# A change to a kernel

A Trainium2 kernel in Tile. Each change is traced through the code before it is run; then its result is given, and at the end why.

## The inputs

From the reference program:

~~~python
D_MODEL = 1024
BATCH = 1
SEQ = 1024
DEPTH = 1
DEC_BATCH = 8
DEC_SEQ = 4
PAST_LEN = 2048
PAGE_SIZE = 128
D_MIX = D_MODEL
N_ATTN_HEADS = 8
HEAD_DIM = 64
ATTN_WIDTH = N_ATTN_HEADS * HEAD_DIM
CONV_CH = D_MIX - ATTN_WIDTH
CONV_W = 3
D_FF = 2816
D_PROJ = 3 * ATTN_WIDTH + N_ATTN_HEADS + 3 * CONV_CH
Q_BLOCK = 128
EPS = 1e-6
FORGET_BIAS_LO = 2.0
FORGET_BIAS_HI = 10.0
kernel_name = 'hymba_fox_shortconv_macaron_step'
_drawn_inputs = setup_inputs
def setup_inputs(seed: int = 0) -> dict:
    key = jax.random.key(seed)
    ks = jax.random.split(key, 24)
    n_pages = PAST_LEN // PAGE_SIZE
    n_used = DEC_BATCH * n_pages
    n_pool = n_used + n_used // 4
    f32 = jnp.float32
    def nrm(k, shape, scale):
        return jax.random.normal(k, shape, f32) * scale
    def gain(k, n):
        return 1.0 + 0.02 * jax.random.normal(k, (DEPTH, n), f32)
    head_bias = jnp.linspace(FORGET_BIAS_LO, FORGET_BIAS_HI, N_ATTN_HEADS, dtype=f32)
    page_table = jax.random.permutation(ks[0], n_pool)[:n_used].reshape(DEC_BATCH, n_pages).astype(jnp.int32)
    return {
        'x_prompt': nrm(ks[1], (BATCH, SEQ, D_MODEL), 1.0),
        'x_sample': nrm(ks[2], (DEC_BATCH, DEC_SEQ, D_MODEL), 1.0),
        'cache_k': nrm(ks[3], (DEPTH, n_pool, PAGE_SIZE, N_ATTN_HEADS, HEAD_DIM), 1.0),
        'cache_v': nrm(ks[4], (DEPTH, n_pool, PAGE_SIZE, N_ATTN_HEADS, HEAD_DIM), 1.0),
        'cache_logf': jax.nn.log_sigmoid(head_bias + jax.random.normal(ks[5], (DEPTH, n_pool, PAGE_SIZE, N_ATTN_HEADS), f32)),
        'state_conv': nrm(ks[6], (DEPTH, DEC_BATCH, CONV_W - 1, CONV_CH), 1.0),
        'page_table': page_table,
        'g_ffn1': gain(ks[7], D_MODEL),
        'w1_ffn1': nrm(ks[8], (DEPTH, D_MODEL, D_FF), D_MODEL ** -0.5),
        'w3_ffn1': nrm(ks[9], (DEPTH, D_MODEL, D_FF), D_MODEL ** -0.5),
        'w2_ffn1': nrm(ks[10], (DEPTH, D_FF, D_MODEL), D_FF ** -0.5),
        'g_mix': gain(ks[11], D_MODEL),
        'w_in': nrm(ks[12], (DEPTH, D_MODEL, D_PROJ), D_MODEL ** -0.5),
        'b_f': head_bias + 0.3 * jax.random.normal(ks[13], (DEPTH, N_ATTN_HEADS), f32),
        'conv_w': nrm(ks[14], (DEPTH, CONV_W, CONV_CH), CONV_W ** -0.5),
        'g_attn_out': gain(ks[15], ATTN_WIDTH),
        'g_conv_out': gain(ks[16], CONV_CH),
        'w_out': nrm(ks[17], (DEPTH, D_MIX, D_MODEL), D_MIX ** -0.5),
        'g_ffn2': gain(ks[18], D_MODEL),
        'w1_ffn2': nrm(ks[19], (DEPTH, D_MODEL, D_FF), D_MODEL ** -0.5),
        'w3_ffn2': nrm(ks[20], (DEPTH, D_MODEL, D_FF), D_MODEL ** -0.5),
        'w2_ffn2': nrm(ks[21], (DEPTH, D_FF, D_MODEL), D_FF ** -0.5),
        'g_final': 1.0 + 0.02 * jax.random.normal(ks[22], (D_MODEL,), f32),
    }
def setup_inputs(seed=0):
    import zlib
    import numpy as np
    out = dict(_drawn_inputs(seed))
    spreads = {}
    factors = {'g_ffn1': 4.656, 'g_attn_out': 5.795, 'g_conv_out': 5.691, 'g_ffn2': 8.0, 'g_final': 2.822}
    for name, (base, spread) in spreads.items():
        noise = np.random.default_rng([zlib.crc32(name.encode()), seed]).standard_normal(out[name].shape)
        drawn = base * np.exp(spread * noise) if base else spread * noise
        out[name] = __import__('jax').numpy.asarray(drawn.astype(out[name].dtype))
    for name, factor in factors.items():
        out[name] = (out[name] * factor).astype(out[name].dtype)
    return out
~~~

## The kernel

This version passes the check below. Parts that the changes do not touch are left out, as marked.

~~~python
import math
from contextlib import ExitStack, nullcontext
import concourse.bass as bass
import concourse.tile as tile
from concourse import mybir
from concourse._compat import with_exitstack
F32 = mybir.dt.float32
F32R = mybir.dt.float32r
BF16 = mybir.dt.bfloat16
I32 = mybir.dt.int32
AF = mybir.ActivationFunctionType
ALU = mybir.AluOpType
AX = mybir.AxisListType
PSUM = bass.MemoryType.PSUM
DRAM = bass.MemoryType.DRAM
P = 128
D = 1024
KD = 8
FF = 2816
NF = FF // P
SEQ = 1024
NS = 32
NB = 8
NT = 4
H = 8
HD = 64
NHP = 4
TOK = SEQ + NS
CH = 264
NCH = 4
MC = 352
NMC = 3
PAGES = 16
PAST = PAGES * P
# ... lines 35 to 45 left out
C_BD = 256
C_SELQ = 768
C_MASKN = 776
C_ONEH = 840
C_SELH = 904
C_N = 1032
G_F1, G_MIX, G_F2, G_FIN, G_AT, G_CO, CW = 0, 8, 16, 24, 32, 36, 40
PRM_N = 52
class Step:
# ... lines 55 to 57 left out
        self.io = ios
        self.after = None
        self.turn = 0
        self.nrs = 2
    def load(self, src, n):
        raw = self.wp.tile([P, n], F32, tag="wraw", bufs=3, name="wraw")
# ... lines 64 to 66 left out
    def split(self, x, n):
        nc = self.nc
        self.turn = (self.turn + 1) % 8
        wp = self.wps[self.turn * len(self.wps) // 8]
        wh = wp.tile([P, n], F32R, tag="wh", bufs=4, name="wh")
        nc.scalar.copy(wh, x)
        wl = wp.tile([P, n], F32R, tag="wl", bufs=4, name="wl")
        nc.vector.tensor_sub(wl, x, wh)
        return wh, wl
    def weight(self, src, n, m=P):
        raw = self.load(src, n)
# ... lines 78 to 85 left out
        nc.tensor.matmul(ps, w[0], x[0], start=start, stop=False)
        nc.tensor.matmul(ps, w[0], x[1], start=False, stop=False)
        nc.tensor.matmul(ps, w[1], x[0], start=False, stop=stop)
    def dot(self, ps, ws, xs, start=True, stop=True):
# ... lines 90 to 93 left out
        return self.ps.tile([P, 512], F32, tag="g", bufs=8, name="ps")[:, :n]
# ... lines 95 to 109 left out
        nc.tensor.matmul(ps, self.ones_r, ah, start=True, stop=False)
        nc.tensor.matmul(ps, self.ones_r, al, start=False, stop=True)
# ... lines 112 to 135 left out
        nc.tensor.matmul(ps, self.ones_r, ah, start=True, stop=False)
        nc.tensor.matmul(ps, self.ones_r, al, start=False, stop=True)
# ... lines 138 to 140 left out
        nc.scalar.activation(rs, ps, AF.Sqrt, bias=self.eps, scale=1.0 / n)
        nc.vector.reciprocal(rs, rs)
        return rs
    def norm(self, ts, col, n, ps=None, short=True, then=None):
        ps = self.bank() if ps is None else ps
# ... lines 146 to 150 left out
        for i, t in enumerate(ts):
            for k in range(4):
                c = col + 4 * i + k
                self.scale(t[:, k, :], t[:, k, :], self.prm[:, c:c + 1], rs)
                if then and k % 2:
                    then(i, k - 1)
    def scale(self, t, x, g, rs):
        self.nc.vector.scalar_tensor_tensor(t, x, g, rs, ALU.mult, ALU.mult)
    def parts(self, hi, lo, x):
        self.nc.scalar.copy(hi, x)
        self.nc.vector.tensor_sub(lo, x, hi)
    def op_tile(self, i):
        return self.opp[i].tile([P, 4, CH], F32R, tag=f"op{i}", bufs=1, name=f"op{i}")
    def op_parts(self, pair, blk, x):
        hi, lo = self.op_tile(14 * pair + 2 * blk), self.op_tile(14 * pair + 2 * blk + 1)
        self.parts(hi, lo, x)
        return [(hi[:, k, :], lo[:, k, :]) for k in range(4)]
    def halves(self, pair, half, top, bot, ops):
        if half == 0:
# ... lines 170 to 175 left out
    def plain_part(self, tiles, ops):
        hi, lo = tiles
        self.parts(hi, lo, self.x1[0])
        ops["B12"] = [(hi[:, k, :], lo[:, k, :]) for k in range(4)]
# ... lines 180 to 193 left out
    def wtiles(self, name, x, w):
        wh, wl = self.split(x, 512)
        w[name] = [(wh[:, i:i + P], wl[:, i:i + P]) for i in range(0, 512, P)]
    def small(self, tag, bufs=2):
        return self.tmp.tile([P, CH], F32, tag=tag, bufs=bufs, name=tag)
    def plain(self, w1, w3, fs, p, ops, h_d, between=None):
        nc = self.nc
        ws = []
        for n, f in enumerate(fs):
# ... lines 203 to 207 left out
            ws.append(w)
            if n == 0 and between:
                between()
        for half in range(2):
            b = (("B11", "B21"), ("B12", "B22"))[half]
            for f, w in zip(fs, ws):
                pg, pu = self.bank(), self.bank()
                self.dot(pg, w["A11"] + w["A12"], ops[b[0]] + ops[b[1]])
                s = self.small(f"s{half}")
# ... lines 217 to 220 left out
                nc.gpsimd.dma_start(h_d[2 * p + half][:, f, :], t)
    def blocked(self, w1, w3, f, pairs, ops, h_d):
# ... lines 223 to 245 left out
        for n, p in order:
# ... lines 247 to 251 left out
            if n == 0:
                z["m1"] = small("m1")
                nc.scalar.copy(z["m1"], ps)
            elif n == 1:
                z["s0"] = small("s0")
                nc.vector.tensor_add(z["s0"], ps, z["m1"])
                nc.scalar.activation(z["s0"], z["s0"], AF.Silu)
# ... lines 259 to 261 left out
            elif n == 3:
                z["m5"] = small("m5")
                nc.scalar.copy(z["m5"], ps)
# ... lines 265 to 275 left out
            else:
                t = small("t")
                nc.vector.tensor_add(t, ps, z["u2"])
                nc.vector.tensor_mul(t, t, z["s0"])
# ... lines 280 to 286 left out
    def down(self, w2, h_d, hp, x_of, done, sections, hb, ends=False):
        nc = self.nc
        xs, accs, sums, sqs, late = {}, {}, {}, {}, []
        def final(c):
            if c in sums:
                nc.tensor.matmul(sums[c], self.ones, sqs[c], start=False, stop=True)
# ... lines 293 to 297 left out
        before = {}
        for n, (cs, f0, f1) in enumerate(sections):
# ... lines 300 to 311 left out
            for c in cs:
                hs[c] = []
                for f in range(f0, f1, 2):
                    u = used % hb
                    p, b = (hp[0], n0) if u < n0 else (hp[1], hb - n0)
                    h = p.tile([P, 2, 2, CH], F32R, tag="h", bufs=b, name="h")
                    used += 1
                    raw = h[:, 1].bitcast(F32)
# ... lines 320 to 322 left out
                    with self.tc.issue_after(tie) if tie else nullcontext():
                        ins[c] = nc.sync.dma_start(raw, h_d[c][:, f:f + 2, :]).ins
                    j += 1
                    self.parts(h[:, 0], h[:, 1], raw)
                    hs[c] += [(h[:, 0, i, :], h[:, 1, i, :]) for i in range(2)]
            live = j
            for d in range(KD):
                if d:
                    self.after = ins[cs[0]] if d < 2 else None
# ... lines 332 to 335 left out
                for c in cs:
# ... lines 337 to 339 left out
                    if late and d % 4 == 0 and c == cs[-1]:
# ... lines 341 to 346 left out
                    nc.vector.scalar_tensor_tensor(x, o, 0.5, x, ALU.mult, ALU.add)
                    if f1 < NF:
                        continue
                    if ends and end:
                        if d == 0:
                            sums[c] = self.bank()
                        else:
                            nc.tensor.matmul(sums[c], self.ones, sqs[c], start=d == 1, stop=False)
# ... lines 355 to 360 left out
                    if d == KD - 1:
                        late.append(c)
        for c in late:
            final(c)
@with_exitstack
def kernel_body(ctx: ExitStack, tc: tile.TileContext, io: dict):
    nc = tc.nc
    K = Step(tc, io)
    cp = ctx.enter_context(tc.tile_pool(name="cp", bufs=1, side="left"))
    K.wp = ctx.enter_context(tc.tile_pool(name="wp", bufs=1, side="left"))
    es_w = ExitStack()
    dp = ctx.enter_context(tc.tile_pool(name="dp", bufs=1, space=DRAM))
    def pool(es, name, side="right", **kw):
        return es.enter_context(tc.tile_pool(name=name, bufs=1, side=side, reuse_waits="tile", **kw))
    cst = cp.tile([P, C_N], F32, name="cst")
    prm = K.prm = cp.tile([P, PRM_N], F32, name="prm")
    bf = cp.tile([H, 1], F32, name="bf")
    ones = K.ones = cp.tile([P, P], F32, name="ones")
    K.ones_r = cp.tile([P, P], F32R, name="ones_r")
    K.eps = cp.tile([P, 1], F32, name="eps")
# ... lines 381 to 389 stand in the diff
    h2_d = [dp.tile([P, NF, CH], F32, name=f"h2_d{c}") for c in range(NCH)]
    qk_d = {(kind, t): [dp.tile([P, SEQ], F32, name=f"{kind}{j}_d{t}") for j in range(2)]
            for kind in "qk" for t in range(NHP)}
    v_d = [dp.tile([P, SEQ], F32, name=f"v_d{t}") for t in range(NHP)]
    co_d = [dp.tile([P, TOK], F32, name=f"co_d{t}") for t in range(4)]
    at_d = [dp.tile([P, TOK], F32, name=f"at_d{t}") for t in range(NHP)]
    qx_d = dp.tile([H, 4, SEQ], F32, name="qx_d")
    kx_d = dp.tile([H, 4, SEQ], F32, name="kx_d")
    K.wps = [K.wp, pool(es_w, "wp2", "left")]
    es_ps = ExitStack()
    K.ps = pool(es_ps, "ps1", space=PSUM)
    es_l, es_r = ExitStack(), ExitStack()
    K.opp = [pool(es_l, "op_l", "left")] * 14 + [pool(es_r, "op_r")] * 14
    K.tmp = pool(es_r, "t1")
    xp = pool(es_r, "x1")
    ops = [{}, {}]
    def first(c):
        ts = [xp.tile([P, 4, CH], F32, tag="x", bufs=4, name="x") for _ in range(2)]
        for i, t in enumerate(ts):
            if c == 0:
                for d in (0, 2):
                    nc.sync.dma_start(t[:, d:d + 2, :], io["xT"][c, :, 4 * i + d:4 * i + d + 2, :])
            else:
                nc.sync.dma_start(t, io["xT"][c, :, 4 * i:4 * i + 4, :])
        if c == 0:
            nc.gpsimd.dma_start(prm, io["prm"])
            nc.vector.memset(ones, 1.0)
            nc.vector.memset(K.eps, EPS)
            nc.scalar.activation(K.small("m5"), K.eps.broadcast_to([P, CH]), AF.Sqrt)
            nc.scalar.copy(K.ones_r, ones)
        if c == 0:
            hl = [[K.op_tile(2 * i + j) for j in range(2)] for i in range(2)]
            def then(i, k):
                K.parts(*(t[:, k:k + 2] for t in hl[i]), ts[i][:, k:k + 2])
            K.norm(ts, G_F1, D, short=False, then=then)
            K.x0 = ts
            for (hi, lo), name in zip(hl, ("B11", "B21")):
                ops[0][name] = [(hi[:, k, :], lo[:, k, :]) for k in range(4)]
            return
        K.norm(ts, G_F1, D, short=c < 2)
        K.halves(c // 2, c % 2, *ts, ops[c // 2])
    def second():
        first(1)
        K.plain_part([K.op_tile(24), K.op_tile(25)], ops[0])
    w1, w3 = io["w1a"], io["w3a"]
    first(0)
    K.plain(w1, w3, (0, 1), 0, ops[0], h1_d, second)
    K.blocks(0, ops[0])
    K.plain(w1, w3, (2,), 0, ops[0], h1_d)
    first(2)
    K.plain(w1, w3, (3,), 0, ops[0], h1_d)
    K.plain(w1, w3, (4,), 0, ops[0], h1_d)
    first(3)
    K.plain(w1, w3, (5,), 0, ops[0], h1_d)
# ... lines 444 to 449 stand in the diff
    es_l.close()
    es_r.close()
    es_x = ExitStack()
    xpool = pool(es_x, "xh", "right")
    XH = xpool.tile([P, KD, TOK], F32R, name="XH")
    XL = xpool.tile([P, KD, TOK], F32R, name="XL")
    with ExitStack() as es:
        hp = [pool(es, "h1", "left"), pool(es, "h1b", "left")]
        xp = pool(es, "x2")
        K.tmp = pool(es, "t2")
        def x_in(c):
            x = xp.tile([P, KD, CH], F32, tag="x", bufs=2, name="x")
            nc.sync.dma_start(x, io["xT"][c])
            return x
        def done1(c, x, ps):
            nc.gpsimd.dma_start(x_d[c], x)
            rs = K.rstd(ps, D)
            cs = slice(c * CH, (c + 1) * CH)
            for k0 in range(0, KD, 4):
                for d in range(k0, k0 + 4):
                    K.scale(x[:, d, :], x[:, d, :], gain(G_MIX, d), rs)
                K.parts(XH[:, k0:k0 + 4, cs], XL[:, k0:k0 + 4, cs], x[:, k0:k0 + 4, :])
        K.nrs = 1
        K.down(io["w2a"], h1_d, hp, x_in, done1, DOWN1, 16, False)
    es_ps.close()
    es_w.close()
    K.wps = [K.wp]
    with ExitStack() as es:
        smp = pool(es, "smp", "left")
        mix = pool(es, "mix", "left")
        pg = es.enter_context(tc.tile_pool(name="pg", bufs=3, space=PSUM, reuse_waits="tile"))
        psc = es.enter_context(tc.tile_pool(name="psc", bufs=2, space=PSUM, reuse_waits="tile"))
        ppv = es.enter_context(tc.tile_pool(name="ppv", bufs=1, space=PSUM, reuse_waits="tile"))
        ptr = es.enter_context(tc.tile_pool(name="ptr", bufs=2, space=PSUM, reuse_waits="tile"))
        pt = mix.tile([P, NB * PAGES], I32, name="pt")
        nc.sync.dma_start(pt, io["pt"].rearrange("b s -> (b s)").rearrange("(o n) -> o n", o=1)
                          .broadcast_to([P, NB * PAGES]))
        ptl = mix.tile([P, 2, PAGES], I32, name="ptl")
        for b in range(NB):
            nc.sync.dma_start(ptl[32 * (b % 4):32 * (b % 4) + 32, b // 4, :],
                              io["pt"][b:b + 1, :].broadcast_to([32, PAGES]))
        cin = mix.tile([P, 2], I32, name="cin")
        nc.sync.dma_start(cin, io["cin"])
# ... lines 493 to 513 stand in the diff
            K.dot(ps, ws, [(XH[:, k, cs], XL[:, k, cs]) for k in range(KD)])
            return ps
        def cols(c):
            return slice(c * MC, min((c + 1) * MC, SEQ)), min(MC, SEQ - c * MC)
        def proj(i, kind, t):
            ws = K.weight(io["w_in"][i], D)
            for c in range(NMC):
                ps = win(ws, c)
                cs, n = cols(c)
                hi = mix.tile([P, MC], F32R, tag="cg", bufs=3, name="zh")
                lo = mix.tile([P, MC], F32R, tag="zl", bufs=2, name="zl")
                if kind == "q":
                    nc.scalar.activation(hi, ps, AF.Copy, scale=0.125)
                    nc.vector.scalar_tensor_tensor(lo, ps, 0.125, hi, ALU.mult, ALU.subtract)
# ... lines 528 to 537 stand in the diff
                    nc.scalar.copy(hi, st)
                    nc.vector.tensor_sub(lo, st, hi)
                    nc.sync.dma_start(io["ko"][t, :, c * MC:(c + 1) * MC], st)
                    if c == NMC - 1:
                        nc.vector.tensor_copy(KS[:, t, :], st[:, n:MC])
                for dst, z in zip(qk_d[kind, t], (hi, lo)):
                    nc.sync.dma_start(dst[:, cs], z[:, :n].bitcast(F32))
                yield
        ext = mix.tile([P, 2, 2, NS], F32, name="ext")
        cq = mix.tile([P, 2], F32, name="cq")
        bN = mix.tile([P, 2, NS], F32, name="bN")
        def forget(other):
            raw = K.load(io["w_fl"], KD * H).rearrange("p (k h) -> p k h", h=H)
            wf = K.wp.tile([P, 512], F32R, tag="wh", bufs=4, name="wf")[:, :KD * (32 + H)]
            nc.vector.memset(wf.bitcast(F32), 0.0)
            wf = wf.rearrange("p (k m) -> p k m", k=KD)
            nc.scalar.copy(wf[:, :, :H], raw)
            nc.vector.tensor_sub(wf[:, :, 32:], raw, wf[:, :, :H])
            z = mix.tile([P, TOK], F32, tag="U", bufs=1, name="z")
            for c in range(NMC):
                if c == NMC - 1:
                    other()
                ps = pg.tile([P, 512], F32, tag="pg", name="pg")[:, :MC]
                cs = slice(c * MC, (c + 1) * MC)
                for k in range(KD):
                    for j, X in enumerate((XH, XL)):
                        nc.tensor.matmul(ps[:32 + H], wf[:, k, :], X[:, k, cs], start=k + j == 0,
                                         stop=k + j == KD)
                nc.scalar.activation(z[:H, cs], ps[:H], AF.Identity, bias=bf)
                nc.vector.tensor_add(z[:H, cs], ps[32:32 + H], z[:H, cs])
            zt = mix.tile([P, 9, H], F32, name="zt")
            nc.gpsimd.memset(zt, 0.0)
            pz = ptr.tile([P, 512], F32, tag="tr", name="pz")
            pzv = pz[:, 0:72].rearrange("p (j h) -> p j h", h=H)
            for j in range(9):
                n = min(P, TOK - j * P)
                nc.tensor.transpose(pzv[:n, j, :], z[:H, j * P:j * P + n], ident[:H, :H])
            nc.vector.tensor_copy(zt[:, 0:8, :], pzv[:, 0:8, :])
            nc.vector.tensor_copy(zt[:NS, 8, :], pzv[:NS, 8, :])
            zf = zt.rearrange("p j h -> p (j h)")
            e = mix.tile([P, 72], F32, name="e")
            s2 = mix.tile([P, 72], F32, name="s2")
            pl = mix.tile([P, 72], F32, name="pl")
            lf = mix.tile([P, 9, H], F32, name="lf")
            nc.scalar.activation(e, zf, AF.Abs)
            nc.scalar.activation(e, e, AF.Exp, scale=-1.0)
            nc.vector.tensor_scalar(s2, e, 2.0, None, ALU.add)
# ... lines 585 to 587 left out
            nc.vector.tensor_scalar(pl, s2, 1.0 / 19, None, ALU.mult)
            for n in range(17, 2, -2):
                nc.vector.scalar_tensor_tensor(pl, pl, 1.0 / n, s2, ALU.add, ALU.mult)
            nc.vector.scalar_tensor_tensor(pl, pl, 1.0, e, ALU.add, ALU.mult)
            nc.vector.tensor_scalar(zf, zf, 0.0, None, ALU.min)
            nc.vector.scalar_tensor_tensor(lf.rearrange("p j h -> p (j h)"), pl, -2.0, zf,
                                           ALU.mult, ALU.add)
            nc.sync.dma_start(io["fo"][0:SEQ, :].rearrange("(j p) h -> p j h", p=P), lf[:, 0:8, :])
            nc.sync.dma_start(io["fo"][SEQ:TOK, :], lf[:NS, 8, :])
            LF = mix.tile([P, TOK], F32, tag="U", bufs=1, name="LF")
            for j0 in range(0, 9, 4):
                pl2 = ptr.tile([P, 512], F32, tag="tr", name="pl2")
                w = 0
                for j in range(j0, min(j0 + 4, 9)):
                    n = min(P, TOK - j * P)
                    nc.tensor.transpose(pl2[:H, w:w + n], lf[:n, j, :], ident[:n, :n])
                    w += n
                nc.scalar.copy(LF[:H, j0 * P:j0 * P + w], pl2[:H, :w])
            T1 = smp.tile([P, PAST + P], F32, tag="S", bufs=1, name="T1")
            T2 = smp.tile([P, PAST + P], F32, tag="B", bufs=1, name="T2")
            C, CHI = T1[:H, 0:SEQ], T1[:H, SEQ:2 * SEQ]
            CLO, CN = T2[:H, 0:SEQ], T2[:H, SEQ:2 * SEQ]
            nc.vector.memset(CN, 1.0)
            nc.vector.tensor_tensor_scan(C, CN, LF[:H, 0:SEQ], zero[:H], ALU.mult, ALU.add)
            for r in range(2):
                nc.sync.dma_start(qx_d[:, r, :], CN)
                nc.sync.dma_start(kx_d[:, 2 + r, :], CN)
            nc.scalar.copy(CHI.bitcast(F32R), C)
            nc.vector.tensor_sub(CLO.bitcast(F32R), C, CHI)
            nc.sync.dma_start(qx_d[:, 2, :], CHI)
            nc.sync.dma_start(qx_d[:, 3, :], CLO)
            nc.vector.tensor_scalar(C, CHI, -1.0, None, ALU.mult)
            nc.vector.tensor_scalar(CN, CLO, -1.0, None, ALU.mult)
            nc.sync.dma_start(kx_d[:, 0, :], C)
            nc.sync.dma_start(kx_d[:, 1, :], CN)
            cn = mix.tile([P, NB, NT], F32, name="cn")
            LS = LF[:H, SEQ:TOK].rearrange("h (b t) -> h b t", t=NT)
# ... lines 625 to 639 stand in the diff
        qs = [proj(t, "q", t) for t in range(NHP)]
        forget(lambda: next(qs[0]))
        for g in qs:
            for _ in g:
# ... lines 644 to 660 stand in the diff
                        raw[:, s, :], src[bass.ds(page, 1)].rearrange("o p c -> p (o c)")))
# ... lines 662 to 688 stand in the diff
            for i in range(4):
                R = smp.tile([P, 4, P], F32, tag="R", bufs=4, name="R")
                for s in range(4):
# ... lines 692 to 794 stand in the diff
                cw = [prm[:, CW + 4 * i + t:CW + 4 * i + t + 1] for i in range(3)]
                U = mix.tile([P, TOK], F32, tag="U", bufs=1, name="U")
                E_ = mix.tile([P, NB, 2 + NT], F32, tag="E", bufs=2, name="E")
                nc.vector.memset(U[:, 0:2], 0.0)
                nc.sync.dma_start(E_[:, :, 0:2], io["state"][t])
                ws = K.weight(io["w_in"][16 + t], D)
                cg = []
                for c in range(NMC):
                    ps = win(ws, c)
                    g_ = mix.tile([P, MC], F32, tag="cg", bufs=3, name="cg")
                    nc.scalar.copy(g_, ps)
                    cg.append(g_)
                    yield
                ws = K.weight(io["w_in"][20 + t], D)
                for c in range(NMC):
                    ps = win(ws, c)
                    cs, n = cols(c)
                    nc.vector.tensor_mul(U[:, 2 + cs.start:2 + cs.stop], ps[:, :n], cg[c][:, :n])
                    if n < MC:
                        nc.vector.tensor_mul(E_[:, :, 2:], ps[:, n:].rearrange("p (b t) -> p b t", t=NT),
                                             cg[c][:, n:].rearrange("p (b t) -> p b t", t=NT))
                    yield
                q.dma_start(io["cpo"][t], U[:, SEQ:SEQ + 2])
                q.dma_start(io["cso"][t], E_[:, :, NT:])
                ys = []
                for c in range(NMC):
                    cs, n = cols(c)
                    y = mix.tile([P, MC], F32, tag="cg", bufs=3, name="y")
                    src = [U[:, i + cs.start:i + cs.stop] for i in range(3)]
                    nc.scalar.activation(y[:, :n], src[0], AF.Copy, scale=cw[0])
                    for i in (1, 2):
                        nc.vector.scalar_tensor_tensor(y[:, :n], src[i], cw[i], y[:, :n], ALU.mult, ALU.add)
                    if n < MC:
                        ye = y[:, n:].rearrange("p (b t) -> p b t", t=NT)
                        nc.scalar.activation(ye, E_[:, :, 0:NT], AF.Copy, scale=cw[0])
                        for i in (1, 2):
                            nc.vector.scalar_tensor_tensor(ye, E_[:, :, i:i + NT], cw[i], ye,
                                                           ALU.mult, ALU.add)
                    ys.append(y)
                ws = K.weight(io["w_in"][12 + t], D)
                for c in range(NMC):
                    ps = win(ws, c)
                    st = mix.tile([P, MC], F32, tag="st", bufs=3, name="st")
                    nc.vector.tensor_mul(st, ps, ys[c])
                    q.dma_start(co_d[t][:, c * MC:(c + 1) * MC], st)
                    yield
        def values():
            for t in range(NHP):
                ws = K.weight(io["w_in"][8 + t], D)
                for c in range(NMC):
                    ps = win(ws, c)
                    cs, n = cols(c)
                    st = mix.tile([P, MC], F32, tag="st", bufs=3, name="st")
                    nc.scalar.copy(st, ps)
                    nc.sync.dma_start(v_d[t][:, cs], st[:, :n])
                    nc.sync.dma_start(io["vo"][t, :, c * MC:(c + 1) * MC], st)
                    if n < MC:
                        nc.vector.tensor_copy(VT[:, t, :], st[:, n:MC])
                    yield
            vnew()
        def chain(*gs):
            for g_ in gs:
                yield from g_
        A = chain(sample(0), sample(1))
        due = 0.0
        for work, rate in ((chain(*(proj(NHP + t, "k", t) for t in range(NHP))), RK),
                           (values(), RV), (conv(), RC)):
            for _ in work:
                due += rate
                while due >= 1:
# ... lines 865 to 869 left out
    for t in range(NHP):
        nc.gpsimd.dma_start(at_d[t][:, SEQ:TOK], atS[:, t, :])
# ... lines 872 to 874 left out
    with ExitStack() as es:
        ap_ = pool(es, "ap", "left")
        ptr = pool(es, "ptr2", space=PSUM)
        ppv = pool(es, "ppv2", space=PSUM)
        pss = pool(es, "pss", space=PSUM)
        RX = HD + 4
        K.tmp = ap_
        def conv_norm(c, co, ps=None):
            cs = slice(c * CH, (c + 1) * CH)
            for t in range(4):
                nc.sync.dma_start(co[:, t, :], co_d[t][:, cs])
            K.norm([co], G_CO, 512, ps, short=c < 3)
            hi, lo = (opc.tile([P, 4, CH], F32R, tag=f"op{14 + 4 * c + j}", bufs=1, name="opc")
                      for j in range(2))
            K.parts(hi, lo, co)
            xo[c] = [(hi[:, k, :], lo[:, k, :]) for k in range(4)]
        def load_v(hp):
            vt = ap_.tile([P, SEQ], F32, tag="vt", bufs=1, name="vt")
            nc.sync.dma_start(vt, v_d[hp])
            V = ap_.tile([P, 8, 2, HD], F32R, tag="V", bufs=2, name="V")
            VF = ap_.tile([P, 8, HD], F32, tag="VF", bufs=2, name="VF")
            for j0 in range(0, 8, 4):
                pt_ = ptr.tile([P, 512], F32, tag="tr", bufs=2, name="ptv")
                for j in range(4):
                    nc.tensor.transpose(pt_[:, j * P:(j + 1) * P],
                                        vt[:, (j0 + j) * P:(j0 + j + 1) * P], ident)
                pv_ = pt_.rearrange("p (j a d) -> p j a d", j=4, a=2)
                nc.scalar.copy(V[:, j0:j0 + 4, 0, :], pv_[:, :, 0, :])
                nc.vector.tensor_sub(V[:, j0:j0 + 4, 1, :], pv_[:, :, 0, :], V[:, j0:j0 + 4, 0, :])
                nc.scalar.copy(VF[:, j0:j0 + 4, :], pv_[:, :, 1, :])
            return V, VF
        def load_qk(h):
            hp, pr = h // 2, slice(HD * (h % 2), HD * (h % 2) + HD)
            KA, KB, QA, QB = (ap_.tile([P, SEQ], F32R, tag=n, bufs=2, name=n)
                              for n in ("KA", "KB", "QA", "QB"))
            (qh, ql), (kh, kl) = qk_d["q", hp], qk_d["k", hp]
            for dst, src in ((KA[:HD], kh[pr, :]), (KA[HD:], kh[pr, :]),
                             (QA[:HD], qh[pr, :]), (QA[HD:], ql[pr, :]),
                             (KB[:HD], kl[pr, :]), (KB[HD:RX], kx_d[h]),
                             (QB[:HD], qh[pr, :]), (QB[HD:RX], qx_d[h])):
                ins = nc.sync.dma_start(dst.bitcast(F32), src)
# ... lines 916 to 918 left out
        def logits(h, i):
            KA, KB, QA, QB = qk[h]
            nk = (i + 1) * P
            qs = slice(i * P, (i + 1) * P)
            S = pss.tile([P, SEQ], F32, tag="S", bufs=2, name="S")
            for k0 in range(0, nk, 512):
                k1 = min(k0 + 512, nk)
                last = k1 == nk
                nc.tensor.matmul(S[:, k0:k1], QA[:, qs], KA[:, k0:k1], start=True, stop=False)
                nc.tensor.matmul(S[:, k0:k1], QB[:RX, qs], KB[:RX, k0:k1], start=False, stop=not last)
                if last:
                    nc.tensor.matmul(S[:, nk - P:nk], idb, diag, start=False, stop=True)
            nm = ap_.tile([P, 1], F32, tag="nm", bufs=4, name="nm")
            nc.vector.tensor_reduce(nm, S[:, :nk], AX.X, ALU.max, negate=True)
            Pr = ap_.tile([P, SEQ], F32, tag="Pr", bufs=PRB, name="Pr")
            sm = ap_.tile([P, 1], F32, tag="sm", bufs=4, name="sm")
            nc.scalar.activation(Pr[:, :nk], S[:, :nk], AF.Exp, bias=nm, accum_out=sm)
            nc.vector.reciprocal(sm, sm)
            nc.vector.tensor_scalar(Pr[:, :nk], Pr[:, :nk], sm, None, ALU.mult)
            return Pr
        def flip(h, i, Pr, pt2):
            c0 = P * (i % 2)
            for j0 in range(0, i + 1, 4):
                n = min(4, i + 1 - j0)
                pt_ = ptr.tile([P, 512], F32, tag="tr", bufs=2, name="ptp")
                for j in range(n):
                    nc.tensor.transpose(pt_[:, j * P:(j + 1) * P],
                                        Pr[:, (j0 + j) * P:(j0 + j + 1) * P], ident)
                pv_ = pt_[:, :n * P].rearrange("p (j q) -> p j q", q=P)
                hi = pt2[0][:, j0:j0 + n, c0:c0 + P]
                nc.scalar.copy(hi, pv_)
                if h not in NATIVE:
                    nc.vector.tensor_sub(pt2[1][:, j0:j0 + n, c0:c0 + P], pv_, hi)
        def weigh(h, m, pt2):
            V, VF = vs[h // 2]
            pr = slice(HD * (h % 2), HD * (h % 2) + HD)
            O = ppv.tile([P, 512], F32, tag="pv", bufs=2, name="O")
            nj = 2 * m + 2
            for j in range(nj):
                c0 = P if j == nj - 1 else 0
                if h in NATIVE:
                    nc.tensor.matmul(O[:HD, c0:256], VF[:, j, :], pt2[0][:, j, c0:], start=j == 0,
# ... lines 961 to 966 left out
            if h in NATIVE:
                nc.scalar.copy(at[pr], O[:HD, :256])
            else:
                nc.scalar.copy(at[pr], O[HD:, :256])
                nc.vector.tensor_add(at[pr], O[:HD, :256], at[pr])
            nc.sync.dma_start(at_d[h // 2][pr, 256 * m:256 * m + 256], at[pr])
        qk, vs, prs, pts = {}, {}, {}, {}
        blocks = [(h, 2 * m + j) for h in range(H) for m in range(4) for j in range(2)]
        qk[0] = load_qk(0)
        def ahead(n):
            if n < len(blocks):
                h, i = blocks[n]
                prs[n] = logits(h, i)
                if n % 8 == 0 and h + 1 < H:
# ... lines 981 to 985 left out
        for n, (h, i) in enumerate(blocks):
# ... lines 987 to 994 left out
            if n in CONV_AT:
                conv_norm(n == CONV_AT[1], ap_.tile([P, 4, CH], F32, tag="co", bufs=1, name="co"),
                          ppv.tile([P, 512], F32, tag="pv", bufs=2, name="pco")[:, :CH])
# ... lines 998 to 1001 left out
    K.ps = pool(es_ps, "ps2", space=PSUM)
# ... lines 1003 to 1010 left out
        ps, bufs = (xp0, 2) if c == 0 else (xp, 6)
        return [ps.tile([P, 4, CH], F32, tag="x", bufs=bufs, name="x") for _ in range(2)]
    with ExitStack() as es:
# ... lines 1014 to 1016 left out
        def attn_norm(c):
            cs = slice(c * CH, (c + 1) * CH)
            a = op_l.tile([P, 4, CH], F32, tag=f"op{4 + c}", bufs=1, name="a")
            for t in range(NHP):
                nc.sync.dma_start(a[:, t, :], at_d[t][:, cs])
            K.norm([a], G_AT, 512, short=c < 2)
            hi, lo = (K.op_tile((16, 20, 24, 8)[c] + j) for j in range(2))
# ... lines 1024 to 1064 left out
    K.after = None
# ... lines 1066 to 1071 left out
    hp = [pool(ctx, "h2", "left"), pool(ctx, "h2b", "left")]
# ... lines 1073 to 1092 left out
def _constants(np):
# ... lines 1094 to 1100 left out
    for g in range(2):
        b, q = 4 * g + r // 32, r % NT
        bb, tt = np.arange(NS) // NT, np.arange(NS) % NT
# ... lines 1104 to 1139 left out
def _results(np, r):
# ... lines 1141 to 1144 left out
    kp, ks = heads(r["ko"])
    vp, vs = heads(r["vo"])
    fo = r["fo"]
    cp = r["cpo"].reshape(512, 2).T.reshape(1, 1, 2, 512)
    cs = r["cso"].reshape(512, NB, 2).transpose(1, 2, 0).reshape(1, NB, 2, 512)
# ... lines 1150 to 1152 left out
def kernel(**inputs):
# ... lines 1154 to 1160 left out
    io = {k: nc.dram_tensor("in_" + k, v.shape, _mybir.dt.from_np(v.dtype), kind="ExternalInput").ap()
          for k, v in arrays.items()}
    for k, shape in _OUTS.items():
        io[k] = nc.dram_tensor("out_" + k, shape, F32, kind="ExternalOutput").ap()
# ... lines 1165 to 1168 left out
~~~

## The check

Each version is built for the chip and then run in the instruction-level simulator with its race detector on. The run must end, and the outputs must be finite and agree with the reference within bounds. A version can fail by a data race, a semaphore race, a deadlock, NaN or inf, wrong values, a read of memory that it has not written, or a refusal by the build. The simulator fills memory that was never written with NaN and refuses most reads of bytes that still belong to an earlier tile. Tile gives a tile its slot at its first write; tiles of one tag take their slots in the order in which the code first writes them, while other ready work may be reordered; a deadlock over slots is found when the kernel is built.

## Change 1, to the kernel above

~~~diff
--- before.py
+++ after.py
@@ -381,9 +381,15 @@
     idb = cp.tile([P, P], BF16, name="idb")
     diag = cp.tile([P, P], BF16, name="diag")
     atS = cp.tile([P, NHP, NS], F32, name="atS")
+    mrow = cp.tile([P, 4 * NS], F32, name="mrow")
     ident = cst[:, C_ID:C_ID + P]
     def gain(col, k):
         return prm[:, col + k:col + k + 1]
+    def by_pair(dst, rows):
+        for hp in range(NHP):
+            for b4 in range(4):
+                r = 32 * hp + 8 * b4
+                nc.sync.dma_start(dst[r:r + 8], rows(32 * b4 + 8 * hp))
     x_d = [dp.tile([P, KD, CH], F32, name=f"x_d{c}") for c in range(NCH)]
     x2_d = [dp.tile([P, KD, CH], F32, name=f"x2_d{c}") for c in range(NCH)]
     h1_d = [dp.tile([P, NF, CH], F32, name=f"h1_d{c}") for c in range(NCH)]
@@ -444,6 +450,7 @@
     K.blocks(1, ops[1])
     nc.sync.dma_start(cst, io["cst"])
     nc.sync.dma_start(bf, io["bf"])
+    by_pair(mrow, lambda r: io["cst"][r:r + 8, C_MASKN:C_MASKN + 4 * NS])
     nc.vector.tensor_copy(idb, ident)
     nc.vector.tensor_copy(diag, cst[:, C_DIAG:C_DIAG + P])
     K.up(w1, w3, N0A, ops, h1_d)
@@ -493,21 +500,22 @@
         idx = mix.tile([P, NB * PAGES], I32, name="idx")
         nc.vector.tensor_scalar(idx, pt, P, None, ALU.mult)
         nc.vector.tensor_tensor(idx, idx, cin[:, 0:1].broadcast_to([P, NB * PAGES]), ALU.add)
+        ido = mix.tile([P, 2, PAGES], I32, name="ido")
+        nc.vector.tensor_scalar(ido, ptl, H, None, ALU.mult)
+        nc.vector.tensor_tensor(ido.rearrange("p g s -> p (g s)"), ido.rearrange("p g s -> p (g s)"),
+                                cin[:, 1:2].broadcast_to([P, 2 * PAGES]), ALU.add)
         idl = mix.tile([P, 2, PAGES], I32, name="idl")
-        nc.vector.tensor_scalar(idl, ptl, H, None, ALU.mult)
-        nc.vector.tensor_tensor(idl.rearrange("p g s -> p (g s)"), idl.rearrange("p g s -> p (g s)"),
-                                cin[:, 1:2].broadcast_to([P, 2 * PAGES]), ALU.add)
+        by_pair(idl, lambda r: ido[r:r + 8])
         def gather(dst, src, ix):
             nc.gpsimd.indirect_dma_start(out=dst, out_offset=None, in_=src,
                                          in_offset=bass.IndirectOffsetOnAxis(ap=ix, axis=0))
-        QZ = smp.tile([P, NHP, NB, 2, H, NT], F32R, name="QZ")
-        nc.gpsimd.memset(QZ.rearrange("p a b c d e -> p (a b c d e)").bitcast(F32), 0.0)
+        QZ = smp.tile([P, 2, NHP, 160], F32, name="QZ")
+        nc.gpsimd.memset(QZ.rearrange("p g a c -> p (g a c)"), 0.0)
+        QD = QZ.rearrange("p g a (b c) -> p g a b c", c=40)
         KS = mix.tile([P, NHP, NS], F32, name="KS")
         VT = mix.tile([P, NHP, NS], F32, name="VT")
-        VSh = smp.tile([P, NHP * P], F32R, name="VSh")
-        VSl = smp.tile([P, NHP * P], F32R, name="VSl")
-        nc.gpsimd.memset(VSh.bitcast(F32), 0.0)
-        nc.gpsimd.memset(VSl.bitcast(F32), 0.0)
+        VS = smp.tile([P, NHP * P], F32, name="VS")
+        nc.gpsimd.memset(VS, 0.0)
         def win(ws, c, m=P):
             ps = pg.tile([P, 512], F32, tag="pg", name="pg")[:m, :MC]
             cs = slice(c * MC, (c + 1) * MC)
@@ -528,10 +536,10 @@
                     if c == NMC - 1:
                         for hh in range(2):
                             pr = slice(HD * hh, HD * hh + HD)
-                            h = 2 * t + hh
-                            for j, z in enumerate((hi, lo)):
-                                src = z[pr, n:MC].rearrange("p (b t) -> p b t", t=NT)
-                                nc.vector.tensor_copy(QZ[pr, t, :, j, h, :], src)
+                            for g in range(2):
+                                src = ps[pr, n + 16 * g:n + 16 * g + 16].rearrange("p (b t) -> p b t", t=NT)
+                                nc.scalar.activation(QD[pr, g, t, :, NT * hh:NT * hh + NT], src, AF.Copy,
+                                                     scale=0.125)
                 else:
                     st = mix.tile([P, MC], F32, tag="st", bufs=3, name="st")
                     nc.scalar.copy(st, ps)
@@ -625,15 +633,17 @@
             nc.vector.tensor_copy(cn[:H, :, 0:1], LS[:, :, 0:1])
             for t in range(1, NT):
                 nc.vector.tensor_add(cn[:H, :, t:t + 1], cn[:H, :, t - 1:t], LS[:, :, t:t + 1])
+            selh = mix.tile([P, P], F32, name="selh")
+            nc.vector.tensor_copy(selh[:H].rearrange("h (a b c) -> h a b c", a=NHP, c=8),
+                                  cst[:H, C_SELH:C_SELH + P].rearrange("h (b a c) -> h a b c", a=NHP, c=8))
             pcn = ptr.tile([P, 512], F32, tag="tr", name="pcn")[:, :NS]
-            nc.tensor.matmul(pcn, cst[:H, C_SELH:C_SELH + P], cn[:H].rearrange("h b t -> h (b t)"),
-                             start=True, stop=True)
+            nc.tensor.matmul(pcn, selh[:H], cn[:H].rearrange("h b t -> h (b t)"), start=True, stop=True)
             for g in range(2):
                 m = ext[:, g, 0, :]
-                nc.vector.tensor_mul(m, pcn, cst[:, C_ONEH + NS * g:C_ONEH + NS * (g + 1)])
+                nc.vector.tensor_mul(m, pcn, mrow[:, NS * (2 + g):NS * (3 + g)])
                 nc.vector.tensor_reduce(cq[:, g:g + 1], m, AX.X, ALU.add)
                 nc.vector.scalar_tensor_tensor(bN[:, g, :], pcn, -1.0,
-                                               cst[:, C_MASKN + NS * g:C_MASKN + NS * (g + 1)],
+                                               mrow[:, NS * g:NS * (g + 1)],
                                                ALU.mult, ALU.add)
         zero = mix.tile([P, 1], F32, name="zero")
         nc.vector.memset(zero, 0.0)
@@ -644,17 +654,17 @@
                 pass
         n_pool = io["kc"].shape[0]
         issued = []
-        chunks = [(io[src], b, j) for g in range(2) for src in ("kc", "vc")
-                  for b in range(4 * g, 4 * g + 4) for j in range(8)]
-        raws, parts = [], []
+        chunks = []
+        for g in range(2):
+            chunks += [(io["kc"], 4 * g + b, j) for j in range(4) for b in range(4)]
+            chunks += [(io["vc"], 4 * g + b, j) for b in range(4) for j in range(4)]
+        raws = []
         def fetch():
-            if len(raws) == len(chunks):
-                return
             src, b, j = chunks[len(raws)]
-            raw = smp.tile([P, 2, 512], F32, tag="kvraw", bufs=4, name="kvraw")
-            for s in range(2):
-                col = b * PAGES + (PAGES - 1 - (2 * j + s))
-                if s == 0:
+            raw = smp.tile([P, 4, 512], F32, tag="kvraw", bufs=4, name="kvraw")
+            for s in range(4):
+                col = b * PAGES + (PAGES - 1 - (4 * j + s))
+                if s % 2 == 0:
                     with (tc.issue_after(issued[-8].ins) if len(issued) >= 8 else nullcontext()):
                         page = nc.sync.value_load(pt[0:1, col:col + 1], min_val=0, max_val=n_pool - 1)
                     issued.append(nc.sync.dma_start(
@@ -662,27 +672,14 @@
                 else:
                     gather(raw[:, s, :], src.rearrange("n p c -> (n p) c"), idx[:, col:col + 1])
             raws.append(raw)
-        def split():
-            if len(parts) == len(chunks):
-                return
-            raw = raws[len(parts)]
-            hi = smp.tile([P, 2, 512], F32R, tag="kvh", bufs=2, name="kvh")
-            nc.scalar.copy(hi, raw)
-            lo = smp.tile([P, 2, 512], F32R, tag="kvl", bufs=2, name="kvl")
-            nc.vector.tensor_sub(lo, raw, hi)
-            parts.append((hi, lo))
         taken = []
         new = []
         def kv_chunk():
             n = len(taken)
             while len(raws) < min(n + 4, len(chunks)):
                 fetch()
-                if len(parts) < len(raws) - 1:
-                    split()
-            while len(parts) < min(n + 2, len(chunks)):
-                split()
             taken.append(n)
-            return parts[n]
+            return raws[n]
         gates = {}
         def load_gates(g):
             gates[g] = []
@@ -692,103 +689,93 @@
                     col = PAGES - 1 - (4 * i + s)
                     gather(R[:, s, :], io["lf"], idl[:, g, col:col + 1])
                 gates[g].append(R)
+        def quarter(hp):
+            return slice(32 * hp, 32 * hp + 32)
         def sample(g):
+            if g == 0:
+                load_gates(0)
             S = smp.tile([P, PAST + P], F32, tag="S", bufs=1, name="S")
             nc.gpsimd.memset(S[:, PAST + NS:], NEG)
-            for b4 in range(4):
-                if g == 0 and b4 == 1:
-                    load_gates(0)
-                if b4 == 1:
-                    B = smp.tile([P, PAST + P], F32, tag="B", bufs=1, name="B")
-                    nc.vector.memset(B[:, 0:1], 0.0)
-                    for i, R in enumerate(gates[g]):
-                        n = 512 if i < 3 else 511
-                        nc.vector.tensor_tensor_scan(B[:, 512 * i + 1:512 * i + 1 + n],
-                                                     ones[:, 0:1].broadcast_to([P, n]),
-                                                     R.rearrange("p s k -> p (s k)")[:, :n],
-                                                     B[:, 512 * i:512 * i + 1], ALU.mult, ALU.add)
-                b = 4 * g + b4
-                rows = slice(32 * b4, 32 * b4 + 32)
-                for j2 in range(4):
-                    ps = psc.tile([P, 512], F32, tag="sc", name="sc")
-                    for half in range(2):
-                        hi, lo = kv_chunk()
-                        for hp in range(NHP):
-                            q = QZ[:, hp, b].rearrange("p c h t -> p (c h t)")
-                            o = ps[:64, 256 * half:256 * half + 256]
-                            ks = slice(hp * P, hp * P + P)
-                            nc.tensor.matmul(o, q, hi[:, :, ks], start=hp == 0, stop=False)
-                            nc.tensor.matmul(o, q, lo[:, :, ks], start=False, stop=hp == NHP - 1)
-                    dst = S[rows, 512 * j2:512 * j2 + 512]
-                    nc.scalar.activation(dst, ps[32:64, :], AF.Identity, bias=cq[rows, g:g + 1])
-                    nc.vector.tensor_add(dst, ps[:32, :], dst)
-                    yield
+            B = smp.tile([P, PAST + P], F32, tag="B", bufs=1, name="B")
+            nc.vector.memset(B[:, 0:1], 0.0)
+            for i, R in enumerate(gates[g]):
+                n = 512 if i < 3 else 511
+                nc.vector.tensor_tensor_scan(B[:, 512 * i + 1:512 * i + 1 + n],
+                                             ones[:, 0:1].broadcast_to([P, n]),
+                                             R.rearrange("p s k -> p (s k)")[:, :n],
+                                             B[:, 512 * i:512 * i + 1], ALU.mult, ALU.add)
             pn = ptr.tile([P, 512], F32, tag="tr", name="pn")[:, :NS]
-            QN = smp.tile([P, NHP, 4, 32], F32, tag="M", bufs=1, name="QN")
-            q4 = QZ[:, :, 4 * g:4 * g + 4].rearrange("p a b c h t -> p a b c (h t)")
-            nc.vector.tensor_add(QN, q4[:, :, :, 0, :], q4[:, :, :, 1, :])
+            QN = smp.tile([P, NHP, 32], F32, tag="QN", bufs=1, name="QN")
+            nc.vector.tensor_copy(QN.rearrange("p a (b c) -> p a b c", c=8), QD[:, g, :, :, :8])
             for hp in range(NHP):
-                nc.tensor.matmul(pn, QN[:, hp].rearrange("p b r -> p (b r)"),
-                                 KS[:, hp, :], start=hp == 0, stop=hp == NHP - 1)
+                nc.tensor.matmul(pn[quarter(hp)], QN[:, hp, :], KS[:, hp, :], start=True, stop=True)
             nc.vector.scalar_tensor_tensor(S[:, PAST:PAST + NS], pn, cq[:, g:g + 1], bN[:, g, :],
                                            ALU.add, ALU.add)
-            nc.vector.tensor_add(S[:, 0:PAST], S[:, 0:PAST], B[:, :PAST])
+            for j in range(4):
+                ps = psc.tile([P, 512], F32, tag="sc", name="sc")
+                for b4 in range(4):
+                    raw = kv_chunk()
+                    for hp in range(NHP):
+                        nc.tensor.matmul(ps[quarter(hp)], QZ[:, g, hp, 32 * b4:32 * b4 + 32],
+                                         raw[:, :, hp * P:hp * P + P], start=b4 == 0, stop=b4 == 3)
+                    if b4 < 3:
+                        yield
+                ks = slice(512 * j, 512 * j + 512)
+                nc.vector.scalar_tensor_tensor(S[:, ks], ps, cq[:, g:g + 1], B[:, ks], ALU.add, ALU.add)
+                yield
             nm = mix.tile([P, 1], F32, tag="nm", bufs=2, name="nm")
             nc.vector.tensor_reduce(nm, S[:, 0:PAST + NS], AX.X, ALU.max, negate=True)
             sm = mix.tile([P, 1], F32, tag="sm", bufs=2, name="sm")
             nc.scalar.activation(S, S, AF.Exp, bias=nm, accum_out=sm)
             nc.vector.reciprocal(sm, sm)
-            nc.vector.tensor_scalar(S, S, sm, None, ALU.mult)
+            if g == 0:
+                load_gates(1)
             yield
-            PTs = [smp.tile([P, PAGES + 1, 2, 2, 32], F32R, tag=t, bufs=1, name="PT") for t in ("PT", "B")]
+            PT = smp.tile([P, PAGES + 1, P], F32, tag="PT", bufs=1, name="PT")
             for s0 in range(0, PAGES + 1, 4):
                 n = min(4, PAGES + 1 - s0)
                 pt_ = ptr.tile([P, 512], F32, tag="tr", name="pt_")
                 for s in range(n):
                     nc.tensor.transpose(pt_[:, s * P:(s + 1) * P], S[:, (s0 + s) * P:(s0 + s + 1) * P], ident)
-                pv_ = pt_[:, :n * P].rearrange("p (s a b r) -> p a s b r", a=2, b=2, r=32)
-                for b2, PT in enumerate(PTs):
-                    nc.scalar.copy(PT[:, s0:s0 + n, :, 0, :], pv_[:, b2])
-                    nc.vector.tensor_sub(PT[:, s0:s0 + n, :, 1, :], pv_[:, b2], PT[:, s0:s0 + n, :, 0, :])
+                nc.scalar.copy(PT[:, s0:s0 + n].rearrange("p s r -> p (s r)"), pt_[:, :n * P])
                 if s0 == 4:
                     yield
-            for b2, PT in enumerate(PTs):
+            yield
+            while not new:
                 yield
-                if g == 0 and b2 == 1:
-                    load_gates(1)
-                M = smp.tile([P, 512], F32, tag="M", bufs=1, name="M")
-                for bb in range(2):
-                    b4 = 2 * b2 + bb
-                    b = 4 * g + b4
-                    pv = ppv.tile([P, 512], F32, tag="pv", name="pv")[:64, :]
-                    for j in range(8):
-                        hi, lo = kv_chunk()
-                        for s in range(2):
-                            w = PT[:, 2 * j + s, bb].rearrange("p c r -> p (c r)")
-                            nc.tensor.matmul(pv, w, hi[:, s, :], start=j == 0 and s == 0, stop=False)
-                            nc.tensor.matmul(pv, w, lo[:, s, :], start=False, stop=False)
-                        if j % 2:
-                            yield
-                    while not new:
+            pv = ppv.tile([P, 512], F32, tag="pv", name="pv")
+            for b4 in range(4):
+                cs = slice(P * b4, P * b4 + P)
+                for j in range(4):
+                    raw = kv_chunk()
+                    for s in range(4):
+                        for hp in range(NHP):
+                            nc.tensor.matmul(pv[quarter(hp), cs], PT[:, 4 * j + s, quarter(hp)],
+                                             raw[:, s, hp * P:hp * P + P], start=j == 0 and s == 0, stop=False)
+                    if j < 3:
                         yield
-                    w = PT[:, PAGES, bb].rearrange("p c r -> p (c r)")
-                    nc.tensor.matmul(pv, w, new[0], start=False, stop=False)
-                    nc.tensor.matmul(pv, w, new[1], start=False, stop=True)
-                    nc.vector.tensor_mul(M[64 * bb:64 * bb + 64, :], pv, cst[:64, C_BD:C_BD + 512])
-                po = ptr.tile([P, 512], F32, tag="tr", name="po")
-                b = 4 * g + 2 * b2
                 for hp in range(NHP):
-                    nc.tensor.matmul(po[:, 8 * hp:8 * hp + 8], M[:, hp * P:(hp + 1) * P],
-                                     cst[:, C_SELQ:C_SELQ + 8], start=True, stop=True)
-                nc.vector.tensor_copy(atS[:, :, 4 * b:4 * b + 8],
-                                      po[:, :32].rearrange("p (a c) -> p a c", a=NHP))
+                    nc.tensor.matmul(pv[quarter(hp), cs], PT[:, PAGES, quarter(hp)],
+                                     new[0][:, hp * P:hp * P + P], start=False, stop=True)
+                yield
+            M = smp.tile([P, 512], F32, tag="M", bufs=1, name="M")
+            nc.scalar.activation(M, pv, AF.Copy, scale=sm)
+            po = ptr.tile([P, 512], F32, tag="tr", name="po")
+            for b4 in range(4):
+                nc.tensor.transpose(po[:, P * b4:P * b4 + P], M[:, P * b4:P * b4 + P], ident)
+            rows = po.rearrange("p (b a c q) -> p b a c q", b=4, a=NHP, c=4)
+            for b4 in range(4):
+                b = 4 * g + b4
+                for hh in range(2):
+                    pr = slice(HD * hh, HD * hh + HD)
+                    nc.vector.tensor_copy(atS[pr, :, NT * b:NT * b + NT],
+                                          rows[pr, b4, :, b4, NT * hh:NT * hh + NT])
         def vnew():
             pv_ = ptr.tile([P, 512], F32, tag="tr", name="pvn")
             for t in range(NHP):
                 nc.tensor.transpose(pv_[:NS, t * P:(t + 1) * P], VT[:, t, :], ident)
-            nc.scalar.copy(VSh[:NS], pv_[:NS])
-            nc.vector.tensor_sub(VSl[:NS], pv_[:NS], VSh[:NS])
-            new.extend((VSh, VSl))
+            nc.scalar.copy(VS[:NS], pv_[:NS])
+            new.append(VS)
         def conv():
             for t in range(4):
                 q = nc.gpsimd if t == 3 else nc.sync
~~~

### Trace

1. Hunks in order.
 - `mrow` [128,128] F32 in `cp`, and helper `by_pair`, which moves row blocks of 8.
 - `mrow` is filled from `io["cst"]` by 16 sync DMAs.
 - `ido` takes the old `idl` arithmetic, and `idl` becomes its row-permuted copy. `QZ` becomes [128,2,4,160] F32 with view `QD`. `VSh`/`VSl` become `VS` F32.
 - `proj` "q" writes `QD` from PSUM on ScalarE.
 - `forget` gets `selh`, and its masks come from `mrow`.
 - `chunks` is reordered into 4-page chunks, `kvraw` doubles, and `split` with `kvh`/`kvl` goes.
 - `sample` is rewritten: gates, `S`, `B`, `pn` first, then scores, softmax, `PT`, `pv`, `M`, `po`. `vnew` writes `VS`.

2. Rows. `r = 32 * hp + 8 * b4` takes old row `32 * b4 + 8 * hp`. First trip hp=0,b4=0: 0 from 0. Middle hp=1,b4=2: 48 from 72. Last hp=3,b4=3: 120 from 120. All 128 rows are covered once. The mask columns are 776..903: MASKN is 64 wide, then ONEH at 840, so `mrow[:, NS * (2 + g):NS * (3 + g)]` is ONEH. `selh` permutes `(b a c)` to `a b c` with 4·4·8=128 columns, so `pcn` has the same row order. `idl` is permuted from `ido` by Tile-tracked DMAs before its gathers. The layouts agree.

3. `QD` columns are 40b+4hh+t. The weights `QZ[:, g, hp, 32 * b4:32 * b4 + 32]` hold, for b4=0, columns 0..31, with data at 0..7. For b4=1 they hold 32..63, data at 40..47; for b4=3, 96..127, data at 120..127. Neighbouring blocks (for b4=2: 40..47 and 120..127 against 64..95) fall outside. So b4 lands on rows 8·b4..8·b4+7 of each quadrant and adds zero elsewhere. The source is `ps[pr, n + 16 * g:n + 16 * g + 16]` with n=320, ending at 352=MC: in bounds, and ScalarE may read PSUM.

4. Do the quarter groups clear each other? `ps[quarter(hp)]` starts at partitions 0, 32, 64, 96, each a full quadrant. On PSUM the Trainium skill says that a first matmul clears the bits of its bank over the quadrants it writes, and that groups in different quadrants are independent. Each quadrant has one start at b4=0 and one stop at b4=3. N is 4·128=512, one bank. Both operands are F32 and each output starts on a column-tile boundary. That closes for the scores.

5. `pv` puts four b4 groups into one bank × quadrant at columns 128·b4. The start of b4=1 clears bits of b4=0, whose data stays. In the code b4=0 ends with `new[0][:, hp * P:hp * P + P], start=False, stop=True` before b4=1 starts, so nothing is added to the old columns afterwards if TensorE keeps that order. An operand that could delay that last matmul is `VS`, and `while not new:` makes its write precede in code. The order is very likely, though no printed line shows the dependency the builder records here.

6. Chunks. Per g there are 16 K and 16 V, total 64, against 16+16 `kv_chunk()` calls per sample, total 64. At n=0 fetches 0..3 fill the four slots. At n=20 fetch 23 takes the slot of 19, already read in code order. At n=63 the `min` stops it. `issued[-8]` still limits the loads ahead. K order is j outer, b inner, as read; V is b outer, j inner, as read. No mismatch. `kvraw` takes 4·8192 bytes, equal to the old raw, hi and lo together, while `QZ` and `VS` shrink.

7. Softmax tail. `S` columns 0..2047 come from the score loop, 2048..2079 from `pn`, 2080.. from the memset, so Exp reads written bytes. `sm` scales `M` by row, in the same row order. `po` column is 128·b4+32a+8c+q, and the copy takes c=b4, q=4hh.., so `atS` gets head hh on its own partitions. Correct.

8. Moved read: who writes `KS` before `pn` reads it? `KS = mix.tile([P, NHP, NS], F32, name="KS")` has no memset. Its only printed writer is `nc.vector.tensor_copy(KS[:, t, :], st[:, n:MC])` in `proj`, for kind "k", at `c == NMC - 1`, once per t. Before `forget` and in the q loop only kind "q" runs, so nothing there writes it.

9. Old `sample(0)` did 16 score yields before `KS[:, hp, :]`. The new one has no `yield` between its first line and `nc.tensor.matmul(pn[quarter(hp)], QN[:, hp, :], KS[:, hp, :], ...)`. Thus the first advance of `A` emits reads of all four `KS[:, hp, :]`.

10. When is that advance? K projection yields 12 times: t=0 at 1..3, and so on to t=3 at 10..12. `KS` is complete just before yield 12. After each yield, `due += rate` and `while due >= 1`. With a rate of 1, the first advance comes after yield 1, when no `KS` column is written. At 0.5 it comes after yield 2, still none. At 0.25 it comes after yield 4, with only t=0 written. Only `RK` below 1/11 puts it after yield 12.

11. Could `RK` be that small? Its value and the loop's body are left out. The diff does not change them. The old sample took roughly 36 advances, so two took about 72 against 12+12+36=60 work steps, an average above one per step. The old 16 yields before `KS` fit a rate near 1 over 12 steps. A rate under 0.09 would leave almost no overlap during K projection, and the old placement of the `KS` read would have had no purpose.

12. Does tracking repair the order? Dependencies follow the traced access history. A later `tensor_copy` into `KS` is a write after this read, so it is ordered behind the read and cannot feed it. The read meets bytes never written.

13. `new` is guarded by `while not new: yield`; no matching guard stands before `KS`. `load_gates(0)`, `cq`, `bN` and `QD` are all written in the q/forget phase, so the other early reads of `sample(0)` close. For g=1 `KS` is long written.

14. Forecast: the row permutation, quadrant groups and chunk ring hold. The fault met first is the `pn` matmul of sample 0 reading `KS` ahead of the K projection, as a read of unwritten memory. It would escape only if the unseen `RK` is under 1/11. The `pv` clearing order is a lesser risk.

Verdict before the run: it reads memory that it has not written, or goes out of bounds (chance of passing: 15 in 100).

### Result

The version read memory that it had not written, or went out of bounds.

~~~text
RuntimeError: Attempt to read data for sbuf tensor KS_9724 (id: 1343) accessed memory that's potentially conflicting with
  - h_8058 (line 317, id: 1112)
~~~

## Trying a fix

Steps 8 to 10 found it. `KS_9724` (id 1343) is read by the `pn` matmul while its bytes still belong to `h_8058` (id 1112), the `h` tile of line 317 in `down`. The read has to return behind the sixteen score yields.

~~~diff
--- before.py
+++ after.py
@@ -705,11 +705,4 @@
                                              R.rearrange("p s k -> p (s k)")[:, :n],
                                              B[:, 512 * i:512 * i + 1], ALU.mult, ALU.add)
-            pn = ptr.tile([P, 512], F32, tag="tr", name="pn")[:, :NS]
-            QN = smp.tile([P, NHP, 32], F32, tag="QN", bufs=1, name="QN")
-            nc.vector.tensor_copy(QN.rearrange("p a (b c) -> p a b c", c=8), QD[:, g, :, :, :8])
-            for hp in range(NHP):
-                nc.tensor.matmul(pn[quarter(hp)], QN[:, hp, :], KS[:, hp, :], start=True, stop=True)
-            nc.vector.scalar_tensor_tensor(S[:, PAST:PAST + NS], pn, cq[:, g:g + 1], bN[:, g, :],
-                                           ALU.add, ALU.add)
             for j in range(4):
                 ps = psc.tile([P, 512], F32, tag="sc", name="sc")
@@ -724,4 +717,11 @@
                 nc.vector.scalar_tensor_tensor(S[:, ks], ps, cq[:, g:g + 1], B[:, ks], ALU.add, ALU.add)
                 yield
+            pn = ptr.tile([P, 512], F32, tag="tr", name="pn")[:, :NS]
+            QN = smp.tile([P, NHP, 32], F32, tag="QN", bufs=1, name="QN")
+            nc.vector.tensor_copy(QN.rearrange("p a (b c) -> p a b c", c=8), QD[:, g, :, :, :8])
+            for hp in range(NHP):
+                nc.tensor.matmul(pn[quarter(hp)], QN[:, hp, :], KS[:, hp, :], start=True, stop=True)
+            nc.vector.scalar_tensor_tensor(S[:, PAST:PAST + NS], pn, cq[:, g:g + 1], bN[:, g, :],
+                                           ALU.add, ALU.add)
             nm = mix.tile([P, 1], F32, tag="nm", bufs=2, name="nm")
             nc.vector.tensor_reduce(nm, S[:, 0:PAST + NS], AX.X, ALU.max, negate=True)
~~~

Four trips of four yields put the `KS` read in advance 17, the same advance as in the passing kernel, whose rates are untouched. `S[:, PAST:PAST + NS]` is still written before the maximum and the Exp. No tile grows. What remains is a fault that the first one hid: the four `pv` groups that share a bank and quadrant, or a value error in the new layout. Both look less likely than a pass. Chance of passing: 80 in 100.

The patched version passed the check.

The run confirms the cause: with the `pn` block behind the sixteen yields the check passes (not run on a chip). This cures the fault, since the writes of `KS` are now traced ahead of its read. It gives up the early `pn` and nothing else of the change. The order still rests on left-out rates and has no guard of its own, unlike `new`, so the count alone protects it. The sixteen yields themselves are not required, as the try has it: any place traced after the last write of `KS` and before the maximum and the Exp would do, for instance behind a guard like the one for `new`. No other printed place needs the same repair.

## Why change 1 failed

The rule comes from Tile's dependency tracking: a read is tied to the writes traced before it, and a write traced later is ordered behind it. Before the change, the 16 score yields in `sample(0)` stood ahead of the same read and let the K projection write `KS` first.

A chip would be harmed: stale bytes, by the message those of an `h` tile, would enter columns `PAST` to `PAST + NS` of `S` for sample 0, with no error (not run).

The trace in hindsight. The forecast named the failing read, and steps 8 to 10 decided it.

Step 12 is false in "The read meets bytes never written": by the message those bytes still belonged to an earlier tile; it is `KS` that had no write yet in the bytes read. Step 13 is false in listing `load_gates(0)` as "written in the q/forget phase": it is called inside `sample(0)`, ahead of its scans.

Step 11 was a guess about the unseen `RK`; the result settles that the first advance came too early. The `pv` groups of steps 5 and 14 stand unchanged in the patched version, which passed; the Trainium skill's page on TensorE has matmuls start and complete in program order.

To carry over. When a change moves a read inside a generator that is interleaved with its producer, count the yields before the read, turn them into producer steps by the rate of the interleaving, and compare them with the producer's step that makes the last write; where the rate is not at hand, guard the read.
